# A change to a kernel

A Trainium2 kernel in Tile. Each change is traced through the code before it is run; then its result is given, and at the end why.

## The inputs

From the reference program:

~~~python
D_MODEL = 1024
BATCH = 1
SEQ = 256
DEPTH = 2
CTX_LEN = 256
GRID_W = 64
N_MIXERS = 4
Q_BLOCK = 128
ROPE_THETA = 10000.0
NORM_EPS = 1e-6
N_MOD = 9
D_FF = 2816
NEG_INF = -1e30
DA_QK_DIM = 64
DA_HEADS = D_MODEL // (2 * DA_QK_DIM)
DA_V_DIM = 2 * DA_QK_DIM
DA_QKV = 2 * DA_HEADS * 2 * DA_QK_DIM + DA_HEADS * DA_V_DIM
GA_HEAD_DIM = 128
GA_HEADS = D_MODEL // GA_HEAD_DIM
GA_KV_HEADS = 2
MLA_HEADS = 16
MLA_Q_RANK = 256
MLA_KV_RANK = 128
MLA_NOPE_DIM = 64
MLA_ROPE_DIM = 32
MLA_V_DIM = 64
SWA_HEAD_DIM = 64
SWA_HEADS = D_MODEL // SWA_HEAD_DIM
SWA_KV_HEADS = 2
WINDOW = 128
BAND = Q_BLOCK + 2 * WINDOW
DEPTH_2 = 1
HEAD_DIM = 64
DSA_GROUPS = ((128, 1), (512, 4), (2048, 16))
DSA_HEADS_PER_GROUP = 4
DSA_HEADS = DSA_HEADS_PER_GROUP * len(DSA_GROUPS)
MOBA_HEADS = 8
MOBA_BLOCK = 256
MOBA_TOPK = 3
MOBA_Q_CHUNK = 64
D_FF_2 = ((8 * D_MODEL // 3 + 127) // 128) * 128
DSA_WIDTH = DSA_HEADS * HEAD_DIM
MOBA_WIDTH = MOBA_HEADS * HEAD_DIM
EPS = 1e-6
NEG = -1e30
def setup_inputs(seed=0):
    out = dict(first_inputs(seed))
    for name, value in second_inputs(seed + 1).items():
        if name != "x":
            out[name + "_2"] = value
    return out
def setup_inputs(seed=0):
    import zlib
    import numpy as np
    out = dict(_drawn_inputs(seed))
    spreads = {}
    factors = {'da_subln': 4.321,
     'ga_q_norm': 8.0,
     'ga_k_norm': 8.0,
     'norm_ffn1_2': 8.0,
     'norm_mix_2': 8.0,
     'norm_ffn2_2': 23.447,
     'norm_final_2': 8.123}
    for name, (base, spread) in spreads.items():
        noise = np.random.default_rng([zlib.crc32(name.encode()), seed]).standard_normal(out[name].shape)
        drawn = base * np.exp(spread * noise) if base else spread * noise
        out[name] = __import__('jax').numpy.asarray(drawn.astype(out[name].dtype))
    for name, factor in factors.items():
        out[name] = (out[name] * factor).astype(out[name].dtype)
    return out
~~~

## The kernel

This version passes the check below. Parts that the changes do not touch are left out, as marked.

~~~python
from contextlib import ExitStack
import concourse.bass as bass
import concourse.tile as tile
from concourse import mybir
from concourse._compat import with_exitstack
F32 = mybir.dt.float32
F32R = mybir.dt.float32r
AF = mybir.ActivationFunctionType
ALU = mybir.AluOpType
AX = mybir.AxisListType
P = 128
D = 1024
KB = D // P
S = 256
DFF = 2816
NJ = DFF // P
EPS = 1e-6
GA_SCALE = 128.0 ** -0.5
N_RAW = 5
N_WS = 8
N_SCR = 6
N_ARENA = 37
class Split:
    def __init__(self, pool, tag, name, nblk, width, lazy=False):
        self.width = width
        self.kpu = 1024 // width
        n = -(-nblk // self.kpu)
        self.hi, self.lo = [None] * n, [None] * n
        self.new = lambda c: pool.tile([P, self.kpu, width], F32R, tag=tag, name=f"{name}_{c}")
        if not lazy:
            for u in range(n):
                self.make(u)
    def make(self, u):
        self.hi[u], self.lo[u] = self.new(f"h{u}"), self.new(f"l{u}")
    def at(self, which, k, c0=0, c1=None):
        if self.hi[k // self.kpu] is None:
            self.make(k // self.kpu)
        u = (self.hi if which == 0 else self.lo)[k // self.kpu]
        return u[:, k % self.kpu, c0:(self.width if c1 is None else c1)]
class Pair:
    def __init__(self, pool, name, nblk):
        self.u = [pool.tile([P, 2, 512], F32R, tag="u", name=f"{name}_p{u}") for u in range(nblk // 2)]
    def both(self, k):
        return self.u[k // 2][:, k % 2, :]
    def at(self, which, k, c0=0, c1=S):
        return self.both(k)[:, S * which + c0:S * which + c1]
class Rec:
    pass
class Order:
    def __init__(self):
        self.todo = []
    def add(self, due, fn):
        self.todo.append((due, len(self.todo), fn))
    def steps(self, due, steps):
        for dt, fn in steps:
            self.add(due + dt, fn)
    def issue(self):
        for _, _, fn in sorted(self.todo, key=lambda x: x[:2]):
            fn()
class Kern:
    def __init__(self, ctx, tc, a):
# ... lines 62 to 64 left out
        ep = lambda **kw: ctx.enter_context(tc.tile_pool(**kw))
# ... lines 66 to 78 left out
    def nm(self, s):
        self.n += 1
        return f"{s}{self.n}"
    def ps(self):
        return self.psp.tile([P, 512], F32, tag="ps", name=self.nm("ps"))
    def unit(self, shape, dt=F32):
        return self.ar.tile(shape, dt, tag="u", name=self.nm("u"))
    def scr(self, shape):
        return self.scrp.tile(shape, F32, tag="scr", name=self.nm("scr"))
    def small(self, n):
        return self.sm.tile([P, n], F32, tag=f"sm{n}", name=self.nm("sm"))
    def asplit(self, nblk, width, lazy=False):
        return Split(self.ar, "u", self.nm("s"), nblk, width, lazy)
    def split(self, hi, lo, src):
        self.nc.scalar.activation(hi, src, AF.Copy)
        self.nc.vector.tensor_tensor(lo, src, hi.bitcast(F32), ALU.subtract)
    def split_scaled(self, hi, lo, src, scale):
        self.nc.scalar.activation(hi, src, AF.Copy, scale=scale)
        self.nc.vector.scalar_tensor_tensor(lo, src, scale, hi.bitcast(F32), ALU.mult, ALU.subtract)
    def mm3(self, out, lhi, llo, rhi, rlo, start, stop):
        mm = self.nc.tensor.matmul
        mm(out, lhi, rhi, start=start, stop=False)
        mm(out, lhi, rlo, start=False, stop=False)
        mm(out, llo, rhi, start=False, stop=stop)
    def mm_pair(self, out, w, x, n):
        mm = self.nc.tensor.matmul
        for b in range(n - 1):
            mm(out, w(b)[0], x.both(b), start=b == 0, stop=False)
        for b in range(n):
            mm(out[:, 0:S], w(b)[1], x.at(0, b), start=False, stop=False)
        mm(out, w(n - 1)[0], x.both(n - 1), start=False, stop=True)
    def halves(self, p):
        f = self.scr([P, S])
        self.nc.scalar.activation(f, p[:, S:512], AF.Copy)
        self.nc.vector.tensor_tensor(f, f, p[:, 0:S], ALU.add)
        return f
    def wdma(self, src, shape):
        raw = self.rawp.tile(shape, F32, tag="raw", name=self.nm("raw"))
        self.nc.sync.dma_start(raw, src)
        return raw
    def wsplit(self, raw, arena=False):
        shape = raw.shape
        if arena:
            hi, lo = self.unit(shape, F32R), self.unit(shape, F32R)
        else:
            hi = self.wsp.tile(shape, F32R, tag="ws", name=self.nm("wh"))
            lo = self.wsp.tile(shape, F32R, tag="ws", name=self.nm("wl"))
        self.split(hi, lo, raw)
        return hi, lo
    def wload(self, src, shape, arena=False):
        return self.wsplit(self.wdma(src, shape), arena)
    def wdma256(self, w, c0):
        return [
            self.wdma(w[512 * x:512 * x + 512, c0:c0 + 256].rearrange("(k p) c -> p k c", p=P), [P, 4, 256])
            for x in range(2)
        ]
    def wcols(self, w, c0, nk=KB):
        return self.wload(w[:, c0:c0 + P].rearrange("(k p) c -> p k c", p=P), [P, nk, P])
    def wrows(self, w, k, arena=False):
        return self.wload(w[k * P:(k + 1) * P, :], [P, D], arena)
    def wpair(self, w, kp, c0, n=512, arena=False):
        return self.wload(
            w[kp * 256:(kp + 1) * 256, c0:c0 + n].rearrange("(k p) c -> p k c", p=P), [P, 2, n], arena
        )
    def setup(self):
        nc, a, cp = self.nc, self.a, self.cp
        self.ident = cp.tile([P, P], F32, name="ident")
        nc.sync.dma_start(self.ident, a["k_ident"])
        self.junk = cp.tile([P, 512], mybir.dt.bfloat16, name="junk")
        self.mhalf = cp.tile([P, 1], F32, name="mhalf")
# ... lines 149 to 154 left out
        self.sc = cp.tile([P, KB, 32], F32, name="sc")
# ... lines 156 to 161 left out
        self.mods = [cp.tile([P, 72, 2], F32, name=f"mods{i}") for i in range(2)]
        self.amod = [cp.tile([P, 3, 2, KB], F32, name=f"amod{i}") for i in range(2)]
        self.gmod = [cp.tile([P, 3, 2, KB], F32, name=f"gmod{i}") for i in range(2)]
        self.sel = cp.tile([P, 2, 2], F32, name="sel")
        self.ones = cp.tile([P, 2, 32], F32, name="ones")
# ... lines 167 to 171 left out
    def setup_late(self):
        nc, a, cp = self.nc, self.a, self.cp
        self.adab.append(self.cols(a["ada_b"][1].rearrange("(k p) -> k p", p=P), 72, "adab1"))
        n2 = self.scr([24, P])
        for i, nme in enumerate(("norm_ffn1_2", "norm_mix_2", "norm_ffn2_2")):
            nc.scalar.dma_start(n2[8 * i:8 * i + 8, :], a[nme].rearrange("b (k p) -> (b k) p", p=P))
        self.n2 = self.cols(None, 24, "n2c", rows=n2)
    def cols(self, src, n, name, rows=None):
        nc = self.nc
        if rows is None:
            rows = self.scr([n, P])
            nc.scalar.dma_start(rows, src)
        pt = self.ps()
        nc.tensor.transpose(pt[:, 0:n], rows, self.ident[0:n, 0:n])
        t = self.cp.tile([P, n], F32, name=name)
        nc.vector.tensor_copy(t, pt[:, 0:n])
        return t
# ... lines 189 to 236 left out
    def modulations(self, groups):
        self.pending += [x for g in groups for x in ((False, self.ada_sums(*g)), (True, self.ada_columns(*g)))]
    def fill(self, n=1, psum=True):
        while n and self.pending and (psum or not self.pending[0][0]):
            if next(self.pending[0][1], self) is self:
                self.pending.pop(0)
            else:
                n -= 1
    def mod_a(self, i, j):
        for s in range(2):
            m = 3 * j + 1
            self.nc.vector.scalar_tensor_tensor(
                self.amod[i][:, j, s, :], self.mods[i][:, m * 8:m * 8 + 8, s], 1.0,
                self.ng[:, (6 * i + 2 * j) * 8:(6 * i + 2 * j) * 8 + 8], ALU.add, ALU.mult,
            )
    def mod_g(self, i, j):
        for s in range(2):
            m = 3 * j + 2
            self.nc.vector.scalar_tensor_tensor(
                self.gmod[i][:, j, s, :], self.mods[i][:, m * 8:m * 8 + 8, s],
                1.0 if j == 1 else 0.5,
                self.ng[:, (6 * i + 2 * j + 1) * 8:(6 * i + 2 * j + 1) * 8 + 8], ALU.mult, ALU.mult,
            )
    def gate_rows(self):
        nc = self.nc
        for i, j in self.rows_due:
            pt = self.ps()
            nc.tensor.transpose(pt[0:16, 0:P], self.gmod[i][:, j, :, :].rearrange("p s k -> p (s k)"), self.ident)
            rows = self.scr([16, P])
            nc.vector.tensor_copy(rows, pt[0:16, 0:P])
            self.grow[i, j] = self.dp.tile([2, D], F32, name=f"grow{i}{j}")
            nc.sync.dma_start(self.grow[i, j].rearrange("s (k p) -> (s k) p", p=P), rows)
        self.rows_due = []
    def spread(self, row):
        g = self.unit([P, D])
        self.nc.sync.dma_start(g, row.to_broadcast([P, D]))
        return g
    def table(self, func):
        self.nc.scalar.activation(self.small(1), self.mhalf, func)
    def half_squares(self, src, ss):
        self.nc.scalar.activation(self.junk, src, AF.Square, scale=1.0 / 32, accum_out=ss)
    def rstd(self, ss):
        nc = self.nc
        v, r = self.small(1), self.small(1)
        nc.vector.scalar_tensor_tensor(v, ss[:, 0:1], EPS, ss[:, 1:2], ALU.add, ALU.add)
        nc.gpsimd.tensor_tensor(r, v, self.mhalf, ALU.pow)
        return r
    def rstd_of(self, ss, n, width):
        nc = self.nc
        v = self.small(width)
        nc.vector.tensor_scalar(v, ss, 1.0 / n, EPS, ALU.mult, ALU.add)
        r = self.small(width)
        nc.gpsimd.tensor_tensor(r, v, self.mhalf[:, 0:1].to_broadcast([P, width]), ALU.pow)
        return r
    def gated(self, h, y, g, half):
        nc = self.nc
        st = Rec()
        st.yg = []
        def products(k):
            if k == 0:
                st.ss = self.small(2)
            t = self.scr([P, 512])
            nc.vector.tensor_tensor(t, y[k], g[:, k * 512:(k + 1) * 512], ALU.mult)
            self.half_squares(y[k], st.ss[:, k:k + 1])
            st.yg.append(t)
        def stat():
            st.r = self.rstd(st.ss)
        def add():
            for k in range(2):
                sl = slice(k * 512, (k + 1) * 512)
                nc.vector.scalar_tensor_tensor(h[:, sl], st.yg[k], st.r, h[:, sl], ALU.mult, ALU.add)
        return [(-half, lambda: products(0)), (0.0, lambda: products(1)), (1.6, stat), (2.6, add)], 3.61, 0.6
    def plain(self, h, y, half, w=0.5):
        def add(k):
            sl = slice(k * 512, (k + 1) * 512)
            self.nc.vector.scalar_tensor_tensor(h[:, sl], y[k], w, h[:, sl], ALU.mult, ALU.add)
        return [(-half, lambda: add(0)), (0.0, lambda: add(1))], 0.8, half
    def begin(self, lT, nk, nt, w, tail):
        c = Rec()
        c.lT, c.nk, c.nt, c.w, c.tail = lT, nk, nt, w, tail
        c.y = [None] * nt
        c.ws = {}
        c.done = set()
        return c
    def load_rows(self, c, ks, arena=False):
        for kk in ks:
            c.ws[kk] = self.wrows(c.w, kk, arena)
    def piece(self, c, t, ks, halves=(0, 1)):
        if c.y[t] is None:
            c.y[t] = [self.ps(), self.ps()]
        for hf in halves:
            sl = slice(hf * 512, (hf + 1) * 512)
            for k in ks:
                hi, lo = c.ws[k]
                self.mm3(c.y[t][hf], c.lT.at(0, k, t * P, (t + 1) * P), c.lT.at(1, k, t * P, (t + 1) * P),
                         hi[:, sl], lo[:, sl], k == 0, k == c.nk - 1)
                c.done.add((t, k))
# ... lines 334 to 346 left out
        step = 0.216 * 6 * tail
# ... lines 348 to 359 left out
    def to_features(self, out_hi, out_lo, src, nb, scale=1.0):
        pt = self.ps().rearrange("p (b t) -> p b t", t=P)
        for b in range(nb):
            self.nc.tensor.transpose(pt[:, b, :], src[:, b * P:(b + 1) * P], self.ident)
        self.split_scaled(out_hi, out_lo, pt[:, 0:nb, :], scale)
    def transposed_probs(self, pT, p, t, nk):
        pt = self.ps().rearrange("p (b t) -> p b t", t=P)
        for b in range(nk):
            self.nc.tensor.transpose(pt[:, b, :], p[:, b * P:(b + 1) * P], self.ident)
        sl = slice(t * P, (t + 1) * P)
        self.split(pT[0][:, 0:nk, sl], pT[1][:, 0:nk, sl], pt[:, 0:nk, :])
    def pipeline(self, items, stages, lags):
        for step in range(len(items) + max(x for x in lags if x is not None)):
            for fn, lag in zip(stages, lags):
                if lag is None:
                    fn(step)
                elif 0 <= step - lag < len(items):
                    fn(items[step - lag])
class Phase:
    T = S
    def __init__(self, k):
        self.k = k
        self.nc = k.nc
        self.a = k.a
        self.nt = self.T // P
    def scale(self, s):
        raise NotImplementedError
    def bias(self, s):
        return None
    def stats(self, t, half=0.0):
        k, h = self.k, self.h[t]
        st = Rec()
        def squares(hf):
            if hf == 0:
                st.ss = k.small(2)
            k.half_squares(h[:, hf * 512:(hf + 1) * 512], st.ss[:, hf:hf + 1])
        def rstd():
            st.r = k.rstd(st.ss)
        def rows():
            self.xn[t] = k.unit([P, D])
            for hf in range(2):
                sl = slice(hf * 512, (hf + 1) * 512)
                self.nc.vector.tensor_scalar(self.xn[t][:, sl], h[:, sl], st.r, None, ALU.mult)
        return [(-half, lambda: squares(0)), (0.0, lambda: squares(1)), (1.0, rstd), (1.8, rows)], 1.85
    def turn(self, tiles, blocks):
# ... lines 405 to 411 left out
        A, B = self.scale(s), self.bias(s)
# ... lines 413 to 424 left out
        self.xT = k.asplit(KB, self.T) if self.T == 512 else Pair(k.ar, k.nm("s"), KB)
# ... lines 426 to 443 left out
    def lead(self, o, t_end):
        pass
    def columns(self, p, w, t0, t1, blocks=range(KB)):
        hi, lo = w
        for b in blocks:
            self.k.mm3(p[:, t0:t1], hi[:, b, :], lo[:, b, :],
                       self.xT.at(0, b, t0, t1), self.xT.at(1, b, t0, t1), b == 0, b == KB - 1)
    def tokens(self, pp, w, kp, tiles, n=512):
        hi, lo = w
        for t in tiles:
            for q in range(2):
                b = 2 * kp + q
                self.k.mm3(pp[t][:, 0:n], self.xT.at(0, b, t * P, (t + 1) * P), self.xT.at(1, b, t * P, (t + 1) * P),
                           hi[:, q, :], lo[:, q, :], b == 0, b == KB - 1)
class Modulated(Phase):
    def __init__(self, k, i, j):
        self.i, self.j = i, j
        super().__init__(k)
    def scale(self, s):
        return self.k.amod[self.i][:, self.j, s, :]
    def bias(self, s):
        m = 3 * self.j
        return self.k.mods[self.i][:, m * 8:m * 8 + 8, s]
    def gates(self):
        self.k.gate_rows()
        self.g = [self.k.spread(self.k.grow[self.i, self.j][s:s + 1, :]) for s in range(self.nout // 2)]
    def residual(self, t, y, half):
        return self.k.gated(self.h[t], y, self.g[t // 2], half)
class Ffn:
    def next_pair(self, q, jp):
        k = self.k
        w, c0 = (self.wg, self.wu)[q]
        self.w[q] = [k.wsplit(x) for x in k.wdma256(w, c0 + jp * 256)]
        self.p[q] = [k.ps(), k.ps()]
    def lead(self, o, t_end):
# ... lines 479 to 484 left out
        def dma(q):
            if q == 0:
                self.raw = [None, None]
            w, c0 = (self.wg, self.wu)[q]
            self.raw[q] = k.wdma256(w, c0)
        def split(q):
            self.w[q] = [k.wsplit(x) for x in self.raw[q]]
            self.p[q] = [k.ps(), k.ps()]
# ... lines 493 to 497 left out
    def lead_tokens(self, o, t_end):
        k = self.k
        self.w, self.p = [None, None], [[None, None] for _ in range(2)]
        self.tw, raw, self.tok = {}, {}, {}
        parts = [(0, 0), (0, 1), (1, 0)]
        def dma(jp, q):
            w, c0 = (self.wg, self.wu)[q]
            raw[jp, q] = k.wdma256(w, c0 + jp * 256)
        def split(jp, q):
            self.tw[jp, q] = [k.wsplit(x, arena=jp > 0) for x in raw[jp, q]]
        for n, (jp, q) in enumerate(parts):
            o.add(t_end - 18.63 + 2.57 * n, lambda jp=jp, q=q: dma(jp, q))
            o.add(t_end - 18.63 + 1 + 2.57 * n, lambda jp=jp, q=q: split(jp, q))
            for t in range(2):
                at = (self.go, self.ready[1] + 0.97 + .1)[t]
                o.add(at + 2.6 * n, lambda jp=jp, q=q, t=t: self.token_half(jp, q, t))
    def token_half(self, jp, q, t):
        if q == 0:
            self.tok[jp, t] = self.k.ps()
        p = self.tok[jp, t][:, 256 * q:256 * q + 256]
        for b in range(KB):
            hi, lo = self.tw[jp, q][b // 4]
            self.k.mm3(p, self.xT.at(0, b, t * P, (t + 1) * P), self.xT.at(1, b, t * P, (t + 1) * P),
                       hi[:, b % 4, :], lo[:, b % 4, :], b == 0, b == KB - 1)
    def token_post(self, jp, t):
        k, nc = self.k, self.nc
        p = self.tok[jp, t]
        sg, hf = k.scr([P, 256]), k.scr([P, 256])
        nc.scalar.activation(sg, p[:, 0:256], AF.Silu)
        nc.vector.tensor_tensor(hf, sg, p[:, 256:512], ALU.mult)
        def turn():
            u, b0, sl = 2 * jp // 4, 2 * jp % 4, slice(t * P, (t + 1) * P)
            k.to_features(self.hT.hi[u][:, b0:b0 + 2, sl], self.hT.lo[u][:, b0:b0 + 2, sl], hf, 2)
        return turn
    def half(self, q, c, t0, t1):
        p = self.p[q][c]
        cc = slice(c * P, (c + 1) * P)
        w = lambda b: [x[:, b % 4, cc] for x in self.w[q][b // 4]]
        if self.T == S:
            self.k.mm_pair(p, w, self.xT, KB)
            return
        for b in range(KB):
            self.k.mm3(p[:, t0:t1], *w(b), self.xT.at(0, b, t0, t1), self.xT.at(1, b, t0, t1), b == 0, b == KB - 1)
    def gate_values(self, pg):
        k, T = self.k, self.T
        x = k.halves(pg) if T == S else pg
        sg = x if T == S else k.scr([P, T])
        self.nc.scalar.activation(sg, x, AF.Silu)
        return sg
    def post(self, j, sg, pu):
        k, T = self.k, self.T
        if T == S:
            pu = k.halves(pu)
        hf = k.scr([P, T])
        self.nc.vector.tensor_tensor(hf, sg, pu, ALU.mult)
        k.split(self.hT.at(0, j), self.hT.at(1, j), hf)
    def body(self, nxt):
        k, T = self.k, self.T
# ... lines 556 to 559 left out
        if T == S:
            first = 2
            self.begun = 0
            (w, c0) = self.wu
            self.tw[1, 1] = [k.wsplit(x) for x in k.wdma256(w, c0 + 256)]
            self.next_pair(0, first)
            for t in range(2):
# ... lines 567 to 574 left out
        for jp in range(first, NJ // 2):
            t0 = self.begun if jp == 0 else 0
            pg = [None, None]
            for q in range(2):
                p = self.p[q]
                for c in range(2):
                    if t0 < T:
                        self.half(q, c, t0, T)
                    if jp:
                        k.fill(2 if q + c == 2 and jp % 2 else 1)
                    if late:
                        late.pop(0)()
# ... lines 587 to 600 left out
    def __init__(self, k, i, j, T):
        self.T = T
        super().__init__(k, i, j)
        self.nout = self.nt
        w = self.a["ffn_w_in"][i, j // 2]
        self.wg, self.wu, self.wd = (w, 0), (w, DFF), self.a["ffn_w_out"][i, j // 2]
class FirstFfn(ModFfn):
    def start(self):
        nc, k, a = self.nc, self.k, self.a
        self.begun = self.T
        self.xT = k.asplit(KB, self.T)
        self.xn = [None] * 4
        self.p = [[k.ps() for _ in range(2)] for _ in range(2)]
# ... lines 614 to 619 left out
        def dma_mod(b):
            mod.append([
                k.wdma(a["ada_w"][0, :, q * D + b * P:q * D + (b + 1) * P].rearrange("(k p) c -> p k c", p=P),
                       [P, KB, P]) for q in range(2)])
        def dma_w(x):
            w[x] = [k.wdma(src[512 * x:512 * x + 512, c0:c0 + 256].rearrange("(k p) c -> p k c", p=P), [P, 4, 256])
                    for src, c0 in (self.wg, self.wu)]
        def split_w(x):
            for q in range(2):
                self.w[q][x] = k.wsplit(w[x][q])
        def mod_products(b):
            pm = k.ps()
            for kk in range(KB):
                for q in range(2):
                    g = 32 * (2 * (kk % 2) + q)
                    nc.tensor.matmul(pm[g:g + 32, 0:P], k.sc[:, kk, :], mod[b][q][:, kk, :],
                                     start=kk < 2, stop=kk >= KB - 2)
            ms = k.scr([P, P])
            nc.scalar.activation(ms, pm[:, 0:P], AF.Copy)
            return pm, ms
        def mod_columns(b, pm, ms):
            pc = pm[:, 256:260].rearrange("p (q s) -> p q s", q=2)
            nc.tensor.matmul(pc, ms, k.sel, start=True, stop=True)
            mv = k.mods[0].rearrange("p (m k) s -> p m k s", k=KB)[:, 0:2, b, :]
            bv = k.adab[0].rearrange("p (m k) -> p m k", k=KB)[:, 0:2, b:b + 1]
            nc.vector.tensor_tensor(mv, pc, bv.to_broadcast([P, 2, 2]), ALU.add)
            nc.vector.scalar_tensor_tensor(k.amod[0][:, 0, :, b], k.mods[0][:, KB + b, :], 1.0,
                                           k.ng[:, b:b + 1].to_broadcast([P, 2]), ALU.add, ALU.mult)
        def turn_in(b):
            pt = k.ps()
            for t in range(4):
                nc.tensor.transpose(pt[:, t * P:(t + 1) * P], self.xn[t][:, b * P:(b + 1) * P], k.ident)
            return pt
        def modulate(b, pt):
            f = k.scr([P, self.T])
            for s in range(2):
                sl = slice(s * S, (s + 1) * S)
                nc.scalar.activation(f[:, sl], pt[:, sl], AF.Identity,
                                     scale=self.scale(s)[:, b:b + 1], bias=self.bias(s)[:, b:b + 1])
            hi, lo = self.xT.at(0, b), self.xT.at(1, b)
            nc.vector.tensor_copy(hi, f)
            nc.vector.tensor_tensor(lo, f, hi.bitcast(F32), ALU.subtract)
        def products(b, q):
            for c in range(2):
                hi, lo = self.w[q][b // 4]
                cc = slice(c * P, (c + 1) * P)
                k.mm3(self.p[q][c], hi[:, b % 4, cc], lo[:, b % 4, cc], self.xT.at(0, b), self.xT.at(1, b),
                      b == 0, b == KB - 1)
        dma_mod(0)
        dma_w(0)
# ... lines 670 to 676 left out
        pt = None
        for b in range(KB + 1):
            if b < KB:
                pm, ms = mod_products(b)
                nt = turn_in(b)
            if b == 0:
                split_w(0)
            if b:
                products(b - 1, 0)
            if b < KB:
                mod_columns(b, pm, ms)
                modulate(b, nt)
# ... lines 689 to 696 left out
class PlainFfn(Ffn, Phase):
    def __init__(self, k, n, wg, wu, wd):
        super().__init__(k)
        self.n = n
        self.wg, self.wu, self.wd = (wg, 0), (wu, 0), wd
    def scale(self, s):
        return self.k.n2[:, 8 * self.n:8 * self.n + 8]
    gates = None
    under = ()
    def residual(self, t, y, half):
        return self.k.plain(self.h[t], y, half)
class DiffAttention(Modulated):
    T = 512
    nout = 4
    def block(self, part, h, r):
        r.part, r.h = part, h
        r.w = self.k.wcols(self.w, part * 1024 + h * P)
        r.p = self.k.ps()
    def lead(self, o, t_end):
        self.w = self.a["da_w_in"][0]
        self.setup(o, t_end)
        self.started = []
        for n, (h, part) in enumerate(((0, 0), (0, 1), (1, 0), (1, 1))):
            r = Rec()
            self.started.append(r)
            o.add(t_end - 8 + 2.6 * n, lambda r=r, h=h, part=part: self.block(part, h, r))
            o.add(self.go + 2.6 * n, lambda r=r: self.columns(r.p, r.w, 0, S))
    def setup(self, o, t_end):
        nc, k, a = self.nc, self.k, self.a
        def consts():
# ... lines 727 to 734 left out
            self.nlam = k.cp.tile([P, 1], F32, name="nlam")
# ... lines 736 to 738 left out
            self.sub = k.cp.tile([P, 1], F32, name="subln")
            nc.sync.dma_start(self.sub, a["da_subln"].rearrange("b d -> d b"))
            nc.vector.tensor_scalar(self.sub, self.sub, 1.0 - lam_init, None, ALU.mult)
            self.onesc = k.cp.tile([P, 1], F32, name="onesc")
# ... lines 743 to 746 left out
    def rope_in(self, r):
        nc, k = self.nc, self.k
        r.dst = k.unit([P, 2, 512], F32R)
        if r.part:
            r.hi = k.unit([P, 2, 512], F32R)
            for m in range(2):
                nc.gpsimd.memset(r.hi[64 - 64 * m:128 - 64 * m, m, :].bitcast(F32), 0.0)
        r.x = k.scr([P, 512])
        nc.scalar.activation(r.x, r.p, AF.Copy)
    def parts(self, r):
        nc = self.nc
        sc = (0.125, 1.0)[r.part]
        half = (slice(0, 64), slice(64, 128))
        for m in range(2):
            p, o = half[m], half[1 - m]
            x = r.x[p, :]
            if r.part:
                nc.scalar.activation(r.hi[p, m, :], x, AF.Copy)
                nc.scalar.activation(r.dst[o, m, :], x, AF.Copy)
                nc.vector.tensor_tensor(r.dst[p, m, :], x, r.hi[p, m, :].bitcast(F32), ALU.subtract)
            else:
                nc.scalar.activation(r.dst[p, m, :], x, AF.Copy, scale=sc)
                nc.vector.scalar_tensor_tensor(r.dst[o, m, :], x, sc, r.dst[p, m, :].bitcast(F32),
                                               ALU.mult, ALU.subtract)
    def rope_out(self, r):
        nc, k = self.nc, self.k
        x = r.x[:, 0:S]
        nc.tensor.matmul(r.p[:, 0:S], self.rt[:, 2, 0:P], x, start=True, stop=True)
        f = k.scr([P, S])
        nc.vector.tensor_tensor(f, r.p[:, 0:S], self.rt[:, 1, :], ALU.mult)
        nc.gpsimd.tensor_tensor(x, x, self.rt[:, 0, :], ALU.mult)
        nc.vector.tensor_tensor(x, f, x, ALU.add)
        self.parts(r)
    def body(self, nxt):
        nc, k, a = self.nc, self.k, self.a
        h = self.h
        hd = k.dp.tile([4, P, D], F32, name="h_spill")
        for t in range(4):
            nc.sync.dma_start(hd[t], h[t])
        self.consts()
        k.table(AF.Exp)
        blocks = [[None, None] for _ in range(8)]
        for r in self.started:
            self.columns(r.p, r.w, S, 512)
            self.rope_in(r)
            blocks[r.h][r.part] = r
        v = [[k.unit([P, 2, 512], F32R) for _ in range(4)] for _ in range(2)]
        for half in range(2):
            pp = [k.ps() for _ in range(4)]
            for kp in range(4):
                self.tokens(pp, k.wpair(self.w, kp, 2048 + half * 512), kp, range(4))
                if half == 0:
                    self.rope_out(self.started[kp])
            for t in range(4):
                k.split(v[0][2 * half + t // 2][:, t % 2, :], v[1][2 * half + t // 2][:, t % 2, :], pp[t])
        self.oT = k.asplit(8, 512)
        todo = []
        late = []
        for hh in range(2, 8):
            for part in range(2):
                r = Rec()
                blocks[hh][part] = r
                def first(r=r, hh=hh, part=part):
                    self.block(part, hh, r)
                    self.columns(r.p, r.w, 0, 512, range(4))
                def second(r=r):
                    self.columns(r.p, r.w, 0, 512, range(4, KB))
                    self.rope_in(r)
                    late.append(lambda: self.rope_out(r))
                todo += [first, second]
        items = []
        for hh in range(8):
            for s in range(2):
                g = Rec()
                g.h, g.s = hh, s
                g.k0, g.nk = (0, 4) if s == 0 else (2, 2)
                for tt in range(2):
                    it = Rec()
                    it.g, it.tt = g, tt
                    items.append(it)
        def scores(it):
            g = it.g
            if it.tt == 0:
                g.den = k.small(4).rearrange("p (t m) -> p t m", m=2)
            t = 2 * g.s + it.tt
            w = g.nk * P
            q, kk, khi = blocks[g.h][0].dst, blocks[g.h][1].dst, blocks[g.h][1].hi
            e = k.unit([P, 2, 512])
            nm = k.small(2)
            den = g.den[:, it.tt, :]
            for sb in range(2):
                sc = k.ps()
                tq, tk = slice(t * P, (t + 1) * P), slice(g.k0 * P, 512)
                nc.tensor.matmul(sc[:, 0:w], q[:, sb, tq], kk[:, sb, tk], start=True, stop=False)
                nc.tensor.matmul(sc[:, 0:w], q[:, sb, tq], khi[:, sb, tk], start=False, stop=True)
                nc.vector.tensor_reduce(nm[:, sb:sb + 1], sc[:, 0:w], AX.X, ALU.max, negate=True)
                nc.scalar.activation(e[:, sb, 0:w], sc[:, 0:w], AF.Exp,
                                     bias=nm[:, sb:sb + 1], accum_out=den[:, sb:sb + 1])
            r, x = k.small(1), k.small(1)
            nc.vector.reciprocal(r, den[:, 1:2])
            nc.vector.scalar_tensor_tensor(x, den[:, 0:1], self.nlam, r, ALU.mult, ALU.mult)
            it.pm = k.scr([P, 512])
            nc.vector.scalar_tensor_tensor(it.pm[:, 0:w], e[:, 1, 0:w], x, e[:, 0, 0:w], ALU.mult, ALU.add)
        def turn(it):
            g = it.g
            if it.tt == 0:
                g.pT = [k.unit([P, 4, S], F32R) for _ in range(2)]
            k.transposed_probs(g.pT, it.pm, it.tt, g.nk)
        def values(it):
            g = it.g
            if it.tt == 0:
                return
            g.po = k.ps()
            c = (g.h % 4) * P
            for b in range(g.nk):
                kb = g.k0 + b
                vh, vl = [x[2 * (g.h // 4) + kb // 2][:, kb % 2, c:c + P] for x in v]
                k.mm3(g.po[:, 0:S], vh, vl, g.pT[0][:, b, :], g.pT[1][:, b, :], b == 0, b == g.nk - 1)
            g.sq = k.scr([P, S])
            nc.scalar.activation(g.sq, g.po[:, 0:S], AF.Square)
        def square_sums(it):
            g = it.g
            if it.tt == 0:
                return
            for tt in range(2):
                nc.tensor.matmul(g.po[:, S + tt:S + tt + 1], g.sq[:, tt * P:(tt + 1) * P], self.onesc,
                                 start=True, stop=True)
            d0 = g.den[:, :, 0]
            v, g.rs = k.small(2), k.small(2)
            nc.vector.scalar_tensor_tensor(v, d0, EPS, d0, ALU.mult, ALU.mult)
            nc.vector.tensor_tensor(v, v, g.po[:, S:S + 2], ALU.add)
            nc.gpsimd.tensor_tensor(g.rs, v, k.mhalf[:, 0:1].to_broadcast([P, 2]), ALU.pow)
        def outs(it):
            g = it.g
            if it.tt == 0:
                return
            of = k.scr([P, S])
            nc.scalar.activation(of, g.po[:, 0:S], AF.Copy, scale=self.sub)
            for tt in range(2):
                nc.tensor.transpose(g.po[:, S + tt * P:S + (tt + 1) * P],
                                    g.rs[:, tt:tt + 1].to_broadcast([P, P]), k.ident)
            nc.vector.tensor_tensor(of, of, g.po[:, S:2 * S], ALU.mult)
            c = slice(g.s * S, (g.s + 1) * S)
            k.split(self.oT.at(0, g.h)[:, c], self.oT.at(1, g.h)[:, c], of)
        def between(step):
            if late:
                late.pop(0)()
            if todo and 24 - len(todo) <= step:
                todo.pop(0)()
            if step in (4, 8, 12):
                k.fill(1)
            for fn in ahead[step]:
                fn()
        c = k.begin(self.oT, 8, 4, a["da_w_out"][0], 4)
        ahead = [[] for _ in range(48)]
        for n, kk in enumerate([24, 24, 26, 29]):
            ahead[kk].append(lambda n=n: k.load_rows(c, (n,)))
        ahead[33].append(self.gates)
        for n, kk in enumerate([28, 29, 31, 33, 34, 35]):
            ahead[kk].append(lambda n=n: k.piece(c, 3 - n // 2, (2 * (n % 2), 2 * (n % 2) + 1)))
        k.pipeline(items, (scores, between, turn, values, square_sums, outs), (0, None, *[1, 2, 3, 5]))
        k.fill(99)
        for t in range(4):
            h[t] = k.unit([P, D])
            nc.sync.dma_start(h[t], hd[t])
        nxt.h = h
        k.contract(c, self.residual, nxt)
class GroupedAttention(Modulated):
    T = 512
    nout = 2
    def lead(self, o, t_end):
        k = self.k
        self.w = self.a["ga_w_in"][0]
        self.pq = [[None] * 2 for _ in range(2)]
        self.rope_tables(o, t_end)
        def piece(kp):
            if kp == 0:
                self.pq[0] = [k.ps() for _ in range(2)]
            self.tokens(self.pq[0], self.wq[kp], kp, range(2))
        self.wq = [None] * 4
        for kp in range(4):
            def load(kp=kp):
                self.wq[kp] = k.wpair(self.w, kp, 0)
            o.add(t_end - 8 + 2.6 * kp, load)
            o.add(self.go + 2.6 * kp, lambda kp=kp: piece(kp))
    def rope_tables(self, o, t_end):
        nc, k, a = self.nc, self.k, self.a
        def load():
            self.rt = k.unit([P, 2, 2, P])
            nc.sync.dma_start(self.rt, a["k_rope128"])
            self.gn = k.unit([P, 2, P])
            nc.sync.dma_start(self.gn[:, 0, :], a["ga_q_norm"].to_broadcast([P, P]))
            nc.sync.dma_start(self.gn[:, 1, :], a["ga_k_norm"].to_broadcast([P, P]))
        def fold():
            rt, gn = self.rt, self.gn
            self.tabs = tabs = k.unit([P, 2, 2, 2, P])
            sw = lambda x: x.rearrange("p (e two) -> p e two", two=2)
            for qk in range(2):
                for t in range(2):
                    nc.vector.tensor_tensor(tabs[:, qk, t, 0, :], rt[:, t, 0, :], gn[:, qk, :], ALU.mult)
                    for par in range(2):
                        nc.vector.tensor_tensor(
                            sw(tabs[:, qk, t, 1, :])[:, :, par], sw(rt[:, t, 1, :])[:, :, par],
                            sw(gn[:, qk, :])[:, :, 1 - par], ALU.mult)
# ... lines 951 to 982 left out
    def body(self, nxt):
# ... lines 984 to 987 left out
        def q_heads(c, t):
            tok = self.heads(self.pq[c][t], t, 0, 4)
            sl = slice(t * P, (t + 1) * P)
            return lambda: k.to_features(qT.hi[c][:, :, sl], qT.lo[c][:, :, sl], tok, 4, GA_SCALE)
        def k_heads(pp, t):
            tok = self.heads(pp[t], t, 1, 2)
            sl = slice(t * P, (t + 1) * P)
            return lambda: k.to_features(kT.hi[0][:, :, sl], kT.lo[0][:, :, sl], tok, 2)
        self.fold()
        k.table(AF.Exp)
        pk = []
        wk = [k.wpair(self.w, kp, 1024, arena=kp >= 2) for kp in range(4)]
        todo = []
        for t in range(4):
            pk.append(k.ps())
            for kp in range(4):
                self.tokens(pk, wk[kp], kp, (t,))
                if kp == 2 and len(todo) > 1 or kp == 3 and todo:
                    todo.pop(0)()
            if t < 2:
                todo.append(q_heads(0, t))
            todo.append(k_heads(pk, t))
            k.split(v[0][:, t, :], v[1][:, t, :], pk[t][:, 256:512])
        self.pq[1] = [None, None]
        wq = [k.wpair(self.w, kp, 512) for kp in range(4)]
        self.pq[1][0] = k.ps()
        for kp in range(4):
            self.tokens(self.pq[1], wq[kp], kp, (0,))
            if kp in (1, 3) and todo:
                todo.pop(0)()
        while todo:
            todo.pop(0)()
        more = [[] for _ in range(32)]
        turns = {}
        def late_piece(kp):
            if kp == 0:
                self.pq[1][1] = k.ps()
                turns[0] = q_heads(1, 0)
            self.tokens(self.pq[1], wq[kp], kp, (1,))
            if kp == 3:
                turns[1] = q_heads(1, 1)
        for kp in range(4):
# ... lines 1030 to 1033 left out
        c = k.begin(oT, 8, 2, a["ga_w_out"][0], 6)
        for step, fn in zip([12, 14, 19, 20], (lambda: k.load_rows(c, (0, 1)), self.gates,
                                         lambda: k.piece(c, 0, (0, 1)), lambda: k.piece(c, 1, (0, 1)))):
            more[step].append(fn)
        items = []
        for x in range(8):
# ... lines 1040 to 1045 left out
        def scores(it):
            g, t = it.g, it.t
            sc = k.ps()
            k.mm3(sc, qT.at(0, g.x, t * P, (t + 1) * P), qT.at(1, g.x, t * P, (t + 1) * P),
                  kT.at(0, g.kv), kT.at(1, g.kv), True, True)
            nm, den, r = k.small(1), k.small(1), k.small(1)
            nc.vector.tensor_reduce(nm, sc, AX.X, ALU.max, negate=True)
# ... lines 1053 to 1057 left out
            else:
                nc.vector.tensor_scalar(it.e, it.e, r, None, ALU.mult)
        def between(step):
            for fn in more[step]:
                fn()
            if step in (4, 6, 8):
                k.fill(1)
        def turn(it):
            g = it.g
            if it.t == 0:
                g.pT = [k.unit([P, 4, S], F32R) for _ in range(2)]
            k.transposed_probs(g.pT, it.e, it.t, 4)
        def values(it):
            g = it.g
            if it.t == 0:
                return
            po = k.ps()
            for b in range(4):
                k.mm3(po[:, 0:S], v[0][:, b, g.kv * P:(g.kv + 1) * P], v[1][:, b, g.kv * P:(g.kv + 1) * P],
                      g.pT[0][:, b, :], g.pT[1][:, b, :], b == 0, b == 3)
            k.split(oT.at(0, g.x), oT.at(1, g.x), po[:, 0:S])
        k.pipeline(items, (scores, between, turn, values), (0, None, 3, 6))
        k.fill(99)
        self.h = nxt.h = self.h[0:2]
        k.contract(c, self.residual, nxt)
class HybridMixer(Phase):
    def scale(self, s):
        return self.k.n2[:, 8:16]
    def residual(self, t, y, half):
        return self.k.plain(self.h[t], y, half, 0.5)
    def project(self, c0):
        k = self.k
        p = k.ps()
        w = k.wcols(self.w, c0)
        k.mm_pair(p, lambda b: [x[:, b, :] for x in w], self.xT, KB)
        return k.halves(p)
    def lead(self, o, t_end):
        nc, k = self.nc, self.k
        self.w = self.a["w_in_2"][0]
        self.pv = [None, None]
        wv = [None] * 4
        def load_pats():
            self.pats = [k.unit([P, 2, 2, S]) for _ in range(2)]
            for x in range(2):
                nc.sync.dma_start(self.pats[x], self.a["k_pats"][:, 2 * x:2 * x + 2])
        def load(kp):
            wv[kp] = k.wpair(self.w, kp, 3328)
        def values(t, kp):
            if kp == 0:
                self.pv[t] = k.ps()
            self.tokens(self.pv, wv[kp], kp, (t,))
        for kp in range(4):
            o.add(t_end - 13 + 2.6 * kp, lambda kp=kp: load(kp))
            for t in range(2):
                at = (self.go, self.ready[1] + 0.97 + .1)[t]
                o.add(at + 1.3 * kp, lambda t=t, kp=kp: values(t, kp))
        o.add(t_end, load_pats)
    def attend(self, jobs, each):
        nc, k = self.nc, self.k
        items = []
        for oT, ob, heads in jobs:
            j = Rec()
            j.dst = (oT.at(0, ob), oT.at(1, ob))
            for hi, grp in enumerate(heads):
                hd = Rec()
                hd.j, hd.grp, hd.first, hd.last = j, grp, hi == 0, hi == len(heads) - 1
                for t in range(2):
                    it = Rec()
                    it.hd, it.t = hd, t
                    items.append(it)
        def scores(it):
            grp, t = it.hd.grp, it.t
            wd = (t + 1) * P
            it.e = e = k.unit([P, len(grp), S])
            for g, (q, kk, n, pat, slope, v) in enumerate(grp):
                sc = k.ps()
# ... lines 1134 to 1145 left out
        def turn(it):
            hd, t = it.hd, it.t
            nk = t + 1
            if t == 0:
                hd.pT = [k.unit([P, 2, 2, S], F32R) for _ in hd.grp]
            for g in range(len(hd.grp)):
                pt = k.ps().rearrange("p (b t) -> p b t", t=P)
                for b in range(nk):
                    nc.tensor.transpose(pt[:, b, :], it.e[:, g, b * P:(b + 1) * P], k.ident)
                sl = slice(t * P, (t + 1) * P)
                k.split(hd.pT[g][:, 0, 0:nk, sl], hd.pT[g][:, 1, 0:nk, sl], pt[:, 0:nk, :])
        def values(it):
            hd = it.hd
# ... lines 1159 to 1161 left out
            if hd.first:
                j.po = k.ps()
            ng = len(hd.grp)
            for g, (q, kk, n, pat, slope, v) in enumerate(hd.grp):
                p = hd.pT[g]
                k.mm3(j.po[:, 0:S], v[0][0], v[1][0], p[:, 0, 0, :], p[:, 1, 0, :], hd.first and g == 0, False)
                k.mm3(j.po[:, P:S], v[0][1], v[1][1], p[:, 0, 1, P:S], p[:, 1, 1, P:S], False,
                      hd.last and g == ng - 1)
            if hd.last:
                k.split(j.dst[0], j.dst[1], j.po[:, 0:S])
        k.pipeline(items, (scores, each, turn, values), (0, None, *[1, 2]))
    def body(self, nxt):
        nc, k, a, h = self.nc, self.k, self.a, self.h
        w = self.w
        hd = k.dp.tile([2, P, D], F32, name="h_spill2")
# ... lines 1177 to 1187 left out
        for x in vb[0] + vb[1] + va[0] + va[1]:
            nc.gpsimd.memset(x.bitcast(F32), 0.0)
        def place(pp, n, dst, head0):
            for t in range(2):
                for x in range(n // 256):
                    u = (head0 + 4 * x) // 4
                    for par in range(2):
                        src = pp[t][:, x * 256:(x + 1) * 256].rearrange(
                            "p (e two d) -> p e two d", two=2, d=64)[:, :, par, :]
                        dv = [z[u].rearrange("p (e two b) c -> p e two b c", two=2, b=2)
                              [:, :, par, t, par * 64:par * 64 + 64] for z in dst]
                        k.split(dv[0], dv[1], src)
        def values(c0, n, dst, head0):
            pp = [k.ps(), k.ps()]
            for kp in range(4):
                self.tokens(pp, k.wpair(w, kp, c0, n), kp, range(2), n)
            place(pp, n, dst, head0)
        def vt(dst, n):
            return [[z[n // 4][:, (n % 4) * 2 + b, :] for b in range(2)] for z in dst]
        def qk(dst, x, c0, is_q):
            src = self.project(c0 + x * P)
            for m in range(2):
                n = 2 * x + m
                u, b = n // 4, n % 4
                p, o = slice(64 * m, 64 * m + 64), slice(64 - 64 * m, 128 - 64 * m)
                if is_q:
                    k.split_scaled(dst[u][p, b, :], dst[u][o, b, :], src[p, :], 0.125)
                else:
                    k.split(dst[1][u][p, b, :], dst[0][u][p, b, :], src[p, :])
                    nc.scalar.activation(dst[0][u][o, b, :], src[p, :], AF.Copy)
# ... lines 1218 to 1222 left out
        todo = []
# ... lines 1224 to 1234 left out
        def up(wsrc, nk, y, x):
            hi, lo = k.wcols(wsrc, x * P, nk)
            p = k.ps()
            for b in range(nk):
                k.mm3(p[:, 0:S], hi[:, b, :], lo[:, b, :], y.at(0, b), y.at(1, b), b == 0, b == nk - 1)
            return p[:, 0:S]
        def gate(c0, x, dst):
            nc.scalar.activation(dst, self.project(c0 + x * P), AF.Tanh, scale=0.5)
        def gated_b(x):
            th = k.scr([P, S])
            gate(4864, x, th)
            nc.vector.scalar_tensor_tensor(fb[x // 4][:, x % 4, :], th, 1.0, up(a["w_up_b_2"][0], 4, yb, x),
                                           ALU.add, ALU.mult)
# ... lines 1248 to 1252 left out
        for x in range(2):
# ... lines 1254 to 1260 left out
            jobs.append((ya, x, heads))
        def each(step):
            for _ in range(2 if step == 20 else 1):
                todo.pop(0)()
# ... lines 1265 to 1269 left out
        def merge(x):
            p = k.ps()
            hi, lo = wa[x // 4]
            cc = slice(x % 4 * P, (x % 4 + 1) * P)
            for b in range(2):
                k.mm3(p[:, 0:S], hi[:, b, cc], lo[:, b, cc], ya.at(0, b), ya.at(1, b), b == 0, b == 1)
            f = k.scr([P, S])
            nc.vector.scalar_tensor_tensor(f, ta[x // 4][:, x % 4, :], 1.0, p[:, 0:S], ALU.add, ALU.mult)
            nc.vector.tensor_tensor(f, f, fb[x // 4][:, x % 4, :], ALU.add)
            k.split(mT.at(0, x), mT.at(1, x), f)
# ... lines 1280 to 1291 left out
        def load():
            self.g = k.unit([P, D])
            nc.sync.dma_start(self.g, a["norm_final_2"].rearrange("(b d) -> b d", b=1).to_broadcast([P, D]))
# ... lines 1295 to 1297 left out
            def squares(hf, t=t, st=st):
                if hf == 0:
                    st.ss = k.small(2)
                k.half_squares(self.h[t][:, hf * 512:(hf + 1) * 512], st.ss[:, hf:hf + 1])
            def store(t=t, st=st):
                r = k.rstd(st.ss)
                x = k.unit([P, D])
                for hf in range(2):
                    sl = slice(hf * 512, (hf + 1) * 512)
                    nc.vector.scalar_tensor_tensor(x[:, sl], self.h[t][:, sl], r, self.g[:, sl], ALU.mult, ALU.mult)
                    nc.sync.dma_start(a["out"][0, t * P:(t + 1) * P, sl], x[:, sl])
            end, half = done[t]
            o.steps(end, [(-half, lambda sq=squares: sq(0)), (0.0, lambda sq=squares: sq(1)), (0.8, store)])
    def body(self, nxt):
        pass
# ... lines 1313 to 1334 left out
def tile_hybrid_stack(ctx: ExitStack, tc: tile.TileContext, a: dict):
    run(Kern(ctx, tc, a))
def constants():
    import numpy as np
    f4 = np.float32
    def rope(rot, by_features=False):
        rows = S // 64
        row = np.repeat(np.arange(rows), 64).astype(f4)
        col = np.tile(np.arange(64), rows).astype(f4)
# ... lines 1344 to 1349 left out
        if by_features:
            swap = np.zeros((P, S), f4)
            swap[np.arange(P), np.arange(P) ^ 1] = 1.0
            return np.ascontiguousarray(
                np.stack([np.tile(cs.T, (2, 1)), np.tile(sn.T, (2, 1)), swap], axis=1))
# ... lines 1355 to 1368 left out
_INS = [
# ... lines 1370 to 1376 left out
def kernel(**inputs):
# ... lines 1378 to 1383 left out
    data = {name: _np.ascontiguousarray(inputs[name]) for name in _INS}
    data.update(constants())
    arrays, aps = {}, {}
    for name, arr in data.items():
        arrays[f"in_{name}_dram"] = arr
        aps[name] = nc.dram_tensor(
            f"in_{name}_dram", arr.shape, _mybir.dt.from_np(arr.dtype), kind="ExternalInput"
        ).ap()
    aps["out"] = nc.dram_tensor("out_0_dram", (1, S, D), _mybir.dt.float32, kind="ExternalOutput").ap()
# ... lines 1393 to 1397 left out
~~~

## The check

Each version is built for the chip and then run in the instruction-level simulator with its race detector on. The run must end, and the outputs must be finite and agree with the reference within bounds. A version can fail by a data race, a semaphore race, a deadlock, NaN or inf, wrong values, a read of memory that it has not written, or a refusal by the build. The simulator fills memory that was never written with NaN and refuses most reads of bytes that still belong to an earlier tile. Tile gives a tile its slot at its first write; tiles of one tag take their slots in the order in which the code first writes them, while other ready work may be reordered; a deadlock over slots is found when the kernel is built.

## Change 1, to the kernel above

~~~diff
--- before.py
+++ after.py
@@ -791,15 +791,26 @@
             self.rope_in(r)
             blocks[r.h][r.part] = r
         v = [[k.unit([P, 2, 512], F32R) for _ in range(4)] for _ in range(2)]
-        for half in range(2):
-            pp = [k.ps() for _ in range(4)]
-            for kp in range(4):
-                self.tokens(pp, k.wpair(self.w, kp, 2048 + half * 512), kp, range(4))
-                if half == 0:
-                    self.rope_out(self.started[kp])
-            for t in range(4):
-                k.split(v[0][2 * half + t // 2][:, t % 2, :], v[1][2 * half + t // 2][:, t % 2, :], pp[t])
+        pp = [k.ps() for _ in range(4)]
+        for kp in range(4):
+            self.tokens(pp, k.wpair(self.w, kp, 2048), kp, range(4))
+            self.rope_out(self.started[kp])
+        for t in range(4):
+            k.split(v[0][t // 2][:, t % 2, :], v[1][t // 2][:, t % 2, :], pp[t])
         self.oT = k.asplit(8, 512)
+        def value_piece(x, t):
+            if t == 0:
+                self.wv = [k.wsplit(raw) for raw in k.wdma256(self.w, 2560 + 256 * x)]
+            if t % 2 == 0:
+                self.pv = k.ps().rearrange("p (t c) -> p t c", t=2)
+            tt = slice(t * P, (t + 1) * P)
+            for b in range(KB):
+                hi, lo = self.wv[b // 4]
+                k.mm3(self.pv[:, t % 2, :], self.xT.at(0, b, tt.start, tt.stop), self.xT.at(1, b, tt.start, tt.stop),
+                      hi[:, b % 4, :], lo[:, b % 4, :], b == 0, b == KB - 1)
+            if t % 2:
+                c = slice(256 * x, 256 * x + 256)
+                k.split(v[0][2 + t // 2][:, :, c], v[1][2 + t // 2][:, :, c], self.pv)
         todo = []
         late = []
         for hh in range(2, 8):
@@ -814,6 +825,9 @@
                     self.rope_in(r)
                     late.append(lambda: self.rope_out(r))
                 todo += [first, second]
+        for x, n in ((1, 20), (0, 12)):
+            todo[n:n] = [lambda x=x, t=t: value_piece(x, t) for t in range(4)]
+        pieces = len(todo)
         items = []
         for hh in range(8):
             for s in range(2):
@@ -891,7 +905,7 @@
         def between(step):
             if late:
                 late.pop(0)()
-            if todo and 24 - len(todo) <= step:
+            while todo and 27 * (pieces - len(todo)) <= pieces * step:
                 todo.pop(0)()
             if step in (4, 8, 12):
                 k.fill(1)
~~~

### Trace

1. Hunks in order.
 - Hunk 1 replaces the two-pass value projection of `DiffAttention.body` by one pass over columns 2048..2559, filling `v[*][0]` and `v[*][1]`. It adds `value_piece(x, t)`, which takes raw weights, `ws` tiles and one `ps` bank per two token tiles, and fills `v[*][2]` and `v[*][3]`.
 - Hunk 2 inserts eight pieces into `todo` and records `pieces`.
 - Hunk 3 changes how `between` drains `todo`: `while todo and 27 * (pieces - len(todo)) <= pieces * step`.

2. First pass. The old half 0 wrote `v[0][2 * 0 + t // 2][:, t % 2, :]`; the new line writes `v[0][t // 2][:, t % 2, :]`, the same tiles. The weights are `wpair(self.w, kp, 2048)`, as for half 0, and `rope_out(self.started[kp])` still runs for kp 0..3. Heads 0 and 1 therefore have q and k before the pipeline. `self.oT` is still made before the pipeline.

3. Shapes of the piece. `wdma256(self.w, 2560 + 256 * x)` gives two raw tiles [128, 4, 256], covering columns 2560..2815 for x=0 and 2816..3071 for x=1. Each row block b uses `self.wv[b // 4]` and `[:, b % 4, :]`, so b=0 uses tile 0 block 0 and b=7 uses tile 1 block 3. The output `self.pv[:, t % 2, :]` is 256 fp32, and two of them make 2 KiB, one bank. The split goes from [128, 2, 256] to `v[0][2 + t // 2][:, :, c]`, also [128, 2, 256]. For t=1 that is tile 2 and for t=3 tile 3. The reader takes `x[2 * (g.h // 4) + kb // 2][:, kb % 2, c:c + P]`, which matches in token and column.

4. Two groups in one bank: does the second `start` damage the first? For t=1 the b=0 product clears the written bits of the whole bank. By the Trainium skill's PSUM page only bits are cleared, not data, and the t=0 group had already issued its last product. Matmuls complete in program order on TensorE, so the first 256 columns keep their sums. This closes. The split reads both halves after the last matmul by Tile's tracked dependency on `self.pv`.

5. Order of `todo`. Before insertion it holds 24 entries, four per head: part 0 first, part 0 second, part 1 first, part 1 second. Insertion at 20 puts the x=1 pieces before head 7; insertion at 12 puts the x=0 pieces before head 5. The result has 32 entries: head 2 at 0..3, head 3 at 4..7, head 4 at 8..11, x=0 at 12..15, head 5 at 16..19, head 6 at 20..23, x=1 at 24..27, head 7 at 28..31. The lambdas bind x and t by default arguments, so nothing is late-bound.

6. When is entry i issued? `pieces` is 32, and entry i goes at the smallest step with 27·i <= 32·step. Entry 0 goes at step 0. Entry 15: 405/32 = 12.7, step 13. Entry 27: 729/32 = 22.8, step 23. Entry 31: 837; step 26 gives 832, which is too small; step 27 gives 864. So entry 31 is issued at step 27.

7. Are the values in time? `items` has four per head, 32 in all, and `values` has lag 2. Head 4 first multiplies at item 17, step 19; the x=0 pieces end at step 13. Head 6 first multiplies at item 25, step 27; the x=1 pieces end at step 23. Both are written before they are read.

8. Are q and k in time? The `second` entry calls `rope_in`, and appends `late.append(lambda: self.rope_out(r))`. `rope_in` creates `r.dst` with `k.unit`, copies PSUM to `r.x`, and for keys zeroes halves of `r.hi`; it writes nothing to `r.dst`. Only `parts`, called from `rope_out`, writes `r.dst`. `between` pops one `late` entry at its head, before draining `todo`, so a rope issued by an entry at step n comes no earlier than step n+1.

9. Per head. Head 2's last entry, 3: 81/32, step 3; rope at 4; first scores at step 8. Head 3's, 7: step 6; rope 7; scores at 12. Head 4's, 11: step 10; rope 11; scores at 16. Head 5's, 19: 513/32 = 16.03, step 17; rope 18; scores at 20. Head 6's, 23: 621/32 = 19.4, step 20; rope 21; scores at 24. All these close.

10. Head 7. Entry 29 (query second): 783/32 = 24.5, step 25, rope at 26. Entry 31 (key second) is issued at step 27, after step 27 has already tried its `late.pop(0)()`. Its rope runs in `between(28)`. Item 28 is the first of head 7, and its scores run at step 28.

11. Which comes first within step 28? `pipeline` loops `for fn, lag in zip(stages, lags)` with stages `(scores, between, turn, values, square_sums, outs)`, so `scores(items[28])` is traced before `between(28)`. Though parts of the printed file are elided, this loop, `rope_in`, `parts` and `scores` in this class are all shown.

12. What does it read? `kk, khi = blocks[7][1].dst, blocks[7][1].hi`, then `nc.tensor.matmul(sc[:, 0:w], q[:, sb, tq], kk[:, sb, tk], ...)`. No instruction before it writes `blocks[7][1].dst`: its writers in `parts` come one stage later. In `khi` only the zeroed halves exist. Could scheduling save it? Dependencies follow program order: the later writes are ordered after this read, not before it. `dst` gets a slot only at its first write, so the operand holds nothing of its own. In the earlier version entry 23 went at step 23 and its rope at 24, four steps ahead.

13. Remaining places. The pieces add no lasting arena tile; `wsplit` without `arena` uses tag `ws`, and the raw size, 4·256 fp32, equals that of `wcols`. `fill(1)` at step 12 falls between pieces t=2 and t=3, each holding only one extra bank; the pool depths and `ada_sums` are left out, so no slot cycle can be shown from the print.

14. Forecast. The placement of value pieces, the bank sharing and heads 2 to 6 come out right. Head 7's keys are read by the first score product at step 28 before any write, on every schedule. The expected failure is a read of memory never written; a builder that rejects such a tile outright, or NaN arising from it, are the lesser alternatives.

Verdict before the run: it reads memory that it has not written, or goes out of bounds (chance of passing: 4 in 100).

### Result

The version read memory that it had not written, or went out of bounds.

~~~text
RuntimeError: Attempt to read data for sbuf tensor u1005_5380 (id: 864) accessed memory that's potentially conflicting with
  - u912_4981 (line 85, id: 795)
~~~

## Trying a fix

Step 12 found it: the refused read of u1005_5380 is likely `blocks[7][1].dst`, unwritten in step 28's scores, on bytes of the earlier arena tile u912_4981, whose line 85 is likely in `unit`. Entry 31 must issue by step 26; the factor 27 prevents that.

~~~diff
--- before.py
+++ after.py
@@ -906,5 +906,5 @@
             if late:
                 late.pop(0)()
-            while todo and 27 * (pieces - len(todo)) <= pieces * step:
+            while todo and 26 * (pieces - len(todo)) <= pieces * step:
                 todo.pop(0)()
             if step in (4, 8, 12):
~~~

Entry 31 needs 806 <= 32 * step, so step 26; its rope runs in `between(27)`, before scores at 28. Pieces end at steps 13 and 22, and no step holds two `second` entries, so `late` never backs up. Earlier entries lengthen some arena lifetimes, but `ws` demand around `load_rows` does not grow: row 2's load at step 26 now follows entry 31. Left-out pool depths leave a small slot risk. Chance of passing: 90 in 100.

The patched version passed the check.

The run confirms that the factor 26 suffices in the simulator; the patched version was not run on a chip. It cures the fault: head 7's key rope is traced at step 27, ahead of its first reader. All pieces stay. Given up is the queue's share of step 27, since the last entry goes at 26. Draining `todo` before the `late` pop would also put the rope at 27 (by arithmetic, not run).

## Why change 1 failed

The rule comes from code order and the message: a read traced before the write has nothing to wait for. Before the change, one entry left `todo` per step, so entry 23 went at step 23, and its rope, one step later through `late`, still came four steps before head 7's first item.

A chip would be harmed: nothing puts head 7's keys there before the read, so the scores of its first item, 28, use another tile's bytes (not run).

The trace in hindsight. The forecast was right, by the real cause. Steps 8, 10 and 11 decided it. Recounted for the failing version: entry 15 at step 13, 23 at 20, 27 at 23, 29 at 25, 31 at 27; value deadlines at steps 19 and 27; all agree. The result settles step 14's alternatives: the build accepted the tile, and the simulator objected to the bytes' previous owner. Step 13 rested on left-out pool depths and `ada_sums`; the patched version keeps the pieces and meets no slot cycle when it is built.

To carry over. When a change re-paces a work queue whose entries defer their writes to a second queue, compute for each entry the step of the deferred write itself, and compare it with its first reader using the stage order within one step.
